# A change to a kernel

A Trainium2 kernel in raw Bass. Each change is traced through the code before it is run; then its result is given, and at the end why.

## The inputs

From the reference program:

~~~python
D_MODEL = 1024
BATCH = 1
SEQ = 256
DEPTH = 1
HEAD_DIM = 64
ATTN_HEADS = 8
ATTN_WIDTH = ATTN_HEADS * HEAD_DIM
ROPE_DIM = HEAD_DIM // 4
ROPE_THETA = 500000.0
DILATED_PATTERNS = ((128, 1), (512, 4), (2048, 16))
HG_HEADS = 4
HG_EXPAND = 128
HG_VDIM = 128
HG_KDIM = HG_HEADS * HG_EXPAND
HG_WIDTH = HG_HEADS * HG_VDIM
HG_CHUNK = 64
MIX_WIDTH = ATTN_WIDTH + HG_WIDTH
IN_SIZES = (ATTN_WIDTH, ATTN_WIDTH, ATTN_WIDTH, HG_KDIM, HG_KDIM, HG_WIDTH, HG_WIDTH)
IN_COLS = sum(IN_SIZES)
D_FF = 2816
EPS = 1e-6
NEG_INF = -1e30
DEPTH_2 = 2
CHUNK = 64
D_A = D_MODEL // 2
S5_H = 16
S5_G = D_A // S5_H
S5_P = 64
DT_MIN = 1e-3
DT_MAX = 1e-1
D_B = D_MODEL - D_A
POOL_WINDOWS = (2, 4, 8, 16)
POOL_GROUPS = len(POOL_WINDOWS)
POOL_C = D_B // POOL_GROUPS
SB_HEADS = 16
SB_HEAD_DIM = D_MODEL // SB_HEADS
SB_BLOCK = 128
N_EXPERTS = 16
N_EXPERT_GROUPS = 4
EXPERTS_PER_GROUP = N_EXPERTS // N_EXPERT_GROUPS
TOP_K = 2
D_EXPERT = 512
PLE_DIM = 256
LN_EPS = 1e-5
F32 = jnp.float32
def setup_inputs(seed=0):
    out = dict(first_inputs(seed))
    for name, value in second_inputs(seed + 1).items():
        if name != "x":
            out[name + "_2"] = value
    return out
def setup_inputs(seed=0):
    import zlib
    import numpy as np
    out = dict(_drawn_inputs(seed))
    spreads = {}
    factors = {'q_norm': 3.985,
     'k_norm': 4.227,
     's5_lambda_re_2': 64.0,
     's5_b_re_2': 3.438,
     'ffn2_norm': 3.438,
     's5_b_im_2': 6.584,
     's5_c_re_2': 2.778,
     's5_c_im_2': 3.234,
     'ln_ffn_g_2': 2.814,
     'ln_ffn_b_2': 2.954}
    for name, (base, spread) in spreads.items():
        noise = np.random.default_rng([zlib.crc32(name.encode()), seed]).standard_normal(out[name].shape)
        drawn = base * np.exp(spread * noise) if base else spread * noise
        out[name] = jnp.asarray(drawn.astype(out[name].dtype))
    for name, factor in factors.items():
        out[name] = (out[name] * factor).astype(out[name].dtype)
    return out
~~~

## The kernel

This version passes the check below. Parts that the changes do not touch are left out, as marked.

~~~python
from contextlib import ExitStack, nullcontext
import math
import numpy as np
import concourse.bass as bass
from concourse import mybir
from concourse.alu_op_type import AluOpType as ALU
F32 = mybir.dt.float32
I32 = mybir.dt.int32
F32R = mybir.dt.float32r
ACT = mybir.ActivationFunctionType
AX = mybir.AxisListType.X
T = 256
D = 1024
# ... lines 14 to 19 left out
GROUPS = 11
# ... lines 21 to 27 left out
    at, out = 0, {}
# ... lines 29 to 35 left out
class Signal:
    def __init__(self, line):
        self.line, self.value = line, {}
# ... lines 39 to 44 left out
    def mark(self, *key, by=1):
        self.line.n += by
        self.value[key] = self.line.n
        return self.line.sem, by
    def at(self, *key):
        return self.line.sem, self.value.get(key, 1)
    def now(self):
        return self.line.sem, self.line.n
# ... lines 53 to 63 left out
def build(nc, a):
    ctx = ExitStack()
    with ctx:
        base = -(-nc.sbuf_base // 512) * 512
        mem = [0]
        def place(name, at, cols, dt=F32):
# ... lines 70 to 78 left out
        XN = sb("XN", 2048)
# ... lines 80 to 108 left out
        banks = [ctx.enter_context(nc.psum_tensor(f"pb{i}", [128, 512], F32)) for i in range(8)]
# ... lines 110 to 115 left out
        def signal(name, on=None):
            return Signal(on or line(name))
        def par(name, lo=0, n=None):
            o, w = po[name]
            return PR[:, o + lo:o + lo + (w - lo if n is None else n)]
# ... lines 121 to 124 left out
        X3 = Xs[:, :].rearrange("p (t d) -> p t d", t=2)
        XN3 = XN[:, :].rearrange("p (t d) -> p t d", t=2)
        XT3 = [XHL[:, z, :, :] for z in range(2)]
# ... lines 128 to 141 left out
        plan, index, whole, first_home, experts_of = [], {}, set(), {}, []
# ... lines 143 to 208 left out
        shared = {index[("ple_gate", i), 3]: index[("ple_gate", i), 0] for i in range(2)}
# ... lines 210 to 216 left out
        for n in range(len(plan)):
            if n in at_layer:
# ... lines 219 to 222 left out
                if i == 0:
                    latest[E0 + 4:E0 + 6] = [index["w_out", 3]] * 2
                latest[ONCE:] = [done, most]
            at = first_home.get(n)
            if at is None:
# ... lines 228 to 234 left out
            if n in shared:
                at = high_home[shared[n]]
# ... lines 237 to 255 left out
        def act_split(e, c, upto):
            for n in range(c.split, min(upto + 1, len(plan))):
                if n not in whole:
                    e.wait_ge(land[home[n]], landed[n])
                    if high_gone[n] >= 0:
                        e.wait_ge(*used.at(high_gone[n]))
                    e.copy(split_of(n)[0], raw_of(n)).then_inc(*high.mark(n))
                c.split = n + 1
        def dve_split(e, c, upto):
            for n in range(c.split, min(upto + 1, len(plan))):
                if n not in whole:
                    h, l = split_of(n)
                    e.wait_ge(*high.at(n))
                    e.tensor_tensor(l, raw_of(n), h.bitcast(F32), ALU.subtract).then_inc(*low.mark(n))
# ... lines 270 to 281 left out
        def sp_stream(e):
            for n, src in enumerate(plan):
                if gone[n] >= 0:
                    e.wait_ge(*used.at(gone[n]))
                if n in in_halves:
# ... lines 287 to 291 left out
                    continue
                if home[n] == PARTED:
                    for k in range(2):
                        e.dma_start(parted[k], src[:, k * 1024:k * 1024 + 1024]).then_inc(land[home[n]], 16)
                    continue
                e.dma_start(raw_of(n), src).then_inc(land[home[n]], 16)
                if n == 0:
# ... lines 299 to 336 stand in the diff
                                        src3[:, t, (2 * kp + k) * 128:(2 * kp + k + 1) * 128], ident)
# ... lines 338 to 368 stand in the diff
            x, P = X3[:, t, h * 512:h * 512 + 512], banks[first + 2 * t + h][:, :]
            if scale_x is None:
                i = e.scalar_tensor_tensor(x, P, scale_acc, x, ALU.mult, ALU.add)
            else:
                i = e.scalar_tensor_tensor(x, x, scale_x, P, ALU.mult, ALU.add)
            i.then_inc(*x_new.mark(key, t, h))
            e.wait_ge(*x_new.now())
        def acc_done(name, last, t, h):
            return used.at(last) if t and h else acc_part.at(name, t, h)
        def pe_finish(e, name, keys, lhs, n, ready=None, first=0):
            blk = [index[key] for key in keys]
            W = [both(split_of(b), lambda x: x.rearrange("p (c n) -> p c n", c=2)) for b in blk]
            last = len(keys) - 1
            steps = [(0, h, j) for j in range(last + 1) for h in range(2)] + [(1, h, j) for h in range(2) for j in range(last + 1)]
            for t, h, j in steps:
                if t == 0 and h == 0:
                    e.wait_ge(*low.at(blk[j]))
                    if ready:
                        e.wait_ge(*ready(j))
# ... lines 388 to 393 left out
                elif j == last:
                    i.then_inc(*acc_part.mark(name, t, h))
        class FFN:
            def __init__(self, key, tag, groups, lag, HT):
# ... lines 398 to 403 left out
                self.last = index[key, "w2", groups - 1]
            def freed(self, n):
                return index[self.key, "w2", (n - self.slots) // 2]
        def order(last):
            return ((0, 0), (1, 0), (0, 1), (1, 1)) if last else ((0, 0), (0, 1), (1, 0), (1, 1))
        def up_bank(n, half):
            return banks[4 + n % 2 * 2 + half][:, :]
        def pe_ffn(e, f):
            def up(n):
                blk, W = weights(e, (f.key, "w13", n), k=8)
                W = both(W, lambda x: x.rearrange("p k (c f) -> p k c f", c=2))
                for half in range(2):
# ... lines 416 to 424 stand in the diff
                    i.then_inc(*(used.mark(blk) if half else f.gated.mark(f.key, n)))
            def down(g):
                blk, W = weights(e, (f.key, "w2", g), c=2)
                e.wait_ge(*f.h_low.at(f.key, 2 * g + 1))
# ... lines 429 to 443 left out
        def act_ffn(e, c, f, aside):
            for g in range(f.groups):
                if g in aside:
                    aside[g]()
                for n in (2 * g, 2 * g + 1):
                    blk, s = index[f.key, "w13", n], n % 4 * 256
                    for half, dst in ((0, HS), (1, HF)):
# ... lines 451 to 454 left out
                        e.copy(dst[:, s:s + 256], up_bank(n, half)[:, 256:512]).then_inc(*f.low_part.mark(f.key, n, half))
# ... lines 456 to 460 left out
                    e.copy(f.hT[0][:, n % f.slots, :], HF[:, s:s + 256]).then_inc(*f.h_high.mark(f.key, n))
                    act_split(e, c, blk + SPLIT)
                if f.lag <= g < f.groups - 1:
                    act_split(e, c, index[f.key, "w2", g - f.lag] + SPLIT)
        def dve_ffn(e, c, f, aside):
            for g in range(f.groups):
                if g in aside:
                    aside[g]()
                for n in (2 * g, 2 * g + 1):
# ... lines 470 to 478 left out
                    e.tensor_tensor(f.hT[1][:, n % f.slots, :], hf, f.hT[0][:, n % f.slots, :].bitcast(F32),
                                    ALU.subtract).then_inc(*f.h_low.mark(f.key, n))
# ... lines 481 to 483 left out
        ffns = [FFN(f"ffn{i}", f"f{i}_", GROUPS, 1, (HTh, HTl)) for i in (1, 2)]
        def pe_down(e, name, lhs3, groups, first=0, kcount=8, by=1, turn=0, free=None, between=None):
            for g in groups:
                blk, W = weights(e, (name, g), c=2)
                for c, t in order(2 * g + 2 == kcount):
                    k = 2 * g + c
                    if c and t == 0 and between:
                        between()
# ... lines 492 to 496 left out
                                both(W, lambda x: x[:, c, h * 512:h * 512 + 512]), k == 0, k == kcount - 1)
                    if k == kcount - 1 and t == 0:
                        i.then_inc(*acc_half.mark(name))
                i.then_inc(*used.mark(blk, by=by))
# ... lines 501 to 509 stand in the diff
        half_done = signal("half_done")
        def pe_tok(e, name, b0, b1, fresh=None, between=None, begun=0):
            for half in range(2):
# ... lines 513 to 520 stand in the diff
                        i.then_inc(*half_done.mark(name))
                i.then_inc(*used.mark(blk))
                if half == 0 and between:
                    between()
        def tok_done(e, name, t):
# ... lines 526 to 531 left out
        lbv = par("lb").rearrange("p (i h) -> p i h", i=2)
        lm, l0, l1, lb1, lbs = small(4), small(4), small(4), small(4), small(4)
        lb_sub, lb_exp, lb_done = signal("lb_sub"), signal("lb_exp"), signal("lb_done")
        def act_constants(e):
            e.wait_ge(l_par, 16)
            e.copy(rwh[:, 0:128], par("rw"))
            e.activation(rwh[:, 128:240], par("rw", 0, 112), ACT.Copy, scale=0.0).then_inc(*rw_high.mark())
            e.wait_ge(l_con, 16)
            e.copy(identr, ident).then_inc(*ident_done.mark())
# ... lines 541 to 543 left out
        def dve_constants(e, c):
            e.wait_ge(*rw_high.at())
            e.tensor_tensor(rwl[:, 0:128], par("rw"), rwh[:, 0:128].bitcast(F32), ALU.subtract)
            e.tensor_scalar(rwl[:, 128:240], par("rw", 0, 112), 0.0, None, ALU.mult).then_inc(*rw_low.mark())
            e.tensor_tensor(lm, lbv[:, 0, :], lbv[:, 1, :], ALU.max).then_inc(*c.chain.mark())
            e.wait_ge(*c.chain.now())
            e.tensor_tensor(l0, lbv[:, 0, :], lm, ALU.subtract)
            e.tensor_tensor(l1, lbv[:, 1, :], lm, ALU.subtract).then_inc(*lb_sub.mark())
# ... lines 552 to 577 left out
        norm_w = [par("qn"), par("kn")]
# ... lines 579 to 754 left out
        def act_mix(e, c):
# ... lines 756 to 764 left out
            e.activation(E2, G, ACT.Exp, scale=-1.0).then_inc(*g_exp.mark("E2"))
# ... lines 766 to 770 left out
            for i in range(2):
                for half in range(2):
                    act_split(e, c, index[("w_tok", i), half] + SPLIT - 1 + (half == 0))
                for t in range(2):
                    tok_done(e, ("w_tok", i), t)
                    Ph = banks[4 + 2 * i + t][:, :].rearrange("p (h d) -> p h d", h=8)
                    e.activation(q4[i][:, t, :, :], Ph, ACT.Square).then_inc(*qk_sq.mark(i, t))
# ... lines 778 to 783 left out
            def turned_qk(i, scale):
                for gp in range(2):
                    e.wait_ge(*qk_turned.at(i, gp))
                    e.activation(qkT[i][:, gp * 512:gp * 512 + 512], turned_bank(i, gp)[:, :], ACT.Copy,
                                 scale=scale).then_inc(*qkt_kept.mark(i, gp))
            def exps(h):
                p = PB[h % NP]
                e.wait_ge(*att_max.at(h))
                e.activation(p[:, 0:128], p[:, 0:128], ACT.Exp, scale=-1.0, bias=nmax[:, 2 * h:2 * h + 1],
                             accum_out=aden[:, 2 * h:2 * h + 1])
                e.activation(p[:, 128:384], p[:, 128:384], ACT.Exp, scale=-1.0, bias=nmax[:, 2 * h + 1:2 * h + 2],
                             accum_out=aden[:, 2 * h + 1:2 * h + 2]).then_inc(*att_exp.mark(h))
            def turned_p(h):
# ... lines 797 to 799 left out
                e.copy(PT[h % NP], banks[4 + h % 2][:, 0:384]).then_inc(*pt_kept.mark(h))
            def values(hp):
                e.wait_ge(*att_v.at(2 * hp + 1))
                e.copy(XT3[0][:, hp, :], banks[6 + hp % 2][:, 0:256]).then_inc(*mix_high.mark("pv", hp))
            def kept_head(h):
                e.wait_ge(*att_masked.at(h))
                e.copy(ksT[:, h * 256:h * 256 + 256], banks[h % 2][:, 256:512]).then_inc(*ks_kept.mark(h))
            def squares(tt):
                e.wait_ge(*rec_out.at(tt))
                for h in range(4):
                    hv = slice(h * 128, h * 128 + 128)
                    i = e.activation(XN3[:, tt, hv], banks[1 - tt][:, hv], ACT.Square,
                                     accum_out=rss[:, 4 * tt + h:4 * tt + h + 1])
# ... lines 813 to 816 left out
            def rec_xt():
                for hp in range(2):
                    e.wait_ge(*rec_turned.at(hp))
                    e.activation(XT3[0][:, 4 + 2 * hp:6 + 2 * hp, :], banks[1 - hp][:, :].rearrange("p (k t) -> p k t", k=2), ACT.Copy,
                                 scale=par("hgn")).then_inc(*mix_high.mark("rec", hp))
# ... lines 822 to 832 left out
            e.copy(prev[:, 0:512], banks[0][:, :]).then_inc(*state_0.mark())
# ... lines 834 to 865 left out
        def dve_mix(e, c):
# ... lines 867 to 881 left out
            e.tensor_tensor(Gt16, gl.to_broadcast([128, 16, 64]), G16, ALU.subtract).then_inc(*g_left.mark())
# ... lines 883 to 923 left out
            def values(hp):
                e.wait_ge(*mix_high.at("pv", hp))
                e.tensor_tensor(XT3[1][:, hp, :], banks[6 + hp % 2][:, 0:256], XT3[0][:, hp, :].bitcast(F32),
                                ALU.subtract).then_inc(*mix_low.mark("pv", hp))
# ... lines 928 to 958 left out
            def rec_xt():
                for hp in range(2):
# ... lines 961 to 963 left out
                    e.scalar_tensor_tensor(XT3[1][:, k, :], banks[1 - hp][:, :].rearrange("p (k t) -> p k t", k=2), par("hgn"),
                                           XT3[0][:, k, :].bitcast(F32), ALU.mult,
                                           ALU.subtract).then_inc(*mix_low.mark("rec", hp))
# ... lines 967 to 1043 left out
        def act_tables(e, c):
            e.activation(dt_, par("ldt"), ACT.Exp).then_inc(*s5_dt.mark())
# ... lines 1046 to 1049 left out
            e.activation(sh, rr, ACT.Sin, scale=0.5).then_inc(*s5_sin.mark())
        def dve_tables(e, c):
            lre, lim = par("lre"), par("lim")
# ... lines 1053 to 1059 left out
            then(e.tensor_scalar(kk, kk, MAGIC, None, ALU.subtract))
# ... lines 1061 to 1082 left out
            then(e.tensor_tensor(fim, fim, t3, ALU.subtract))
            e.tensor_tensor(fim, fim, den, ALU.mult).then_inc(*s5_f.mark())
        def act_lam(e, step):
# ... lines 1086 to 1088 left out
            else:
# ... lines 1090 to 1092 left out
                e.activation(lk_dt, lk_im, ACT.Sin, scale=0.5).then_inc(*k_sin.mark())
        def dve_lam(e, c, step):
# ... lines 1095 to 1097 left out
            if step == 0:
# ... lines 1099 to 1102 left out
                then(e.tensor_scalar(lk_t, lk_t, MAGIC, None, ALU.subtract))
# ... lines 1104 to 1112 left out
        def pool_tables(e, c):
# ... lines 1114 to 1119 left out
            def times(out, re, im, x, y, sign, view):
# ... lines 1121 to 1123 left out
                e.tensor_tensor(d, re, y, ALU.mult)
                then(e.tensor_tensor(f, im, x, ALU.mult))
                e.tensor_tensor(out[0], a, b, ALU.subtract if sign > 0 else ALU.add)
                return e.tensor_tensor(out[1], f, d, ALU.add if sign > 0 else ALU.subtract)
            def by_lane(x):
# ... lines 1129 to 1134 stand in the diff
            for l in range(1, 4):
                then(times([CW[:, l, x, :, :] for x in range(2)], CW[:, l - 1, 0, :, :], CW[:, l - 1, 1, :, :], lanes(lam_re),
                           lanes(lam_im), -1, by_lane))
            e.memset(CS5[:, :, 0, :, 0:1], 1.0)
            e.memset(CS5[:, :, 1, :, 0:1], 0.0)
# ... lines 1140 to 1143 left out
            def double():
# ... lines 1145 to 1147 left out
                e.tensor_tensor(cn, t3, t4, ALU.subtract)
# ... lines 1149 to 1153 left out
            while n < 64:
# ... lines 1155 to 1162 left out
                e.tensor_tensor(c1, a, b, ALU.subtract)
# ... lines 1164 to 1199 left out
        def pe_recent(e):
            e.wait_ge(l_sb, 16)
            e.wait_ge(*tables_done.at())
            for q in range(4):
                for x in range(2):
                    for a_ in range(4):
                        r, j = slice(32 * a_, 32 * a_ + 32), 4 * q + a_
# ... lines 1207 to 1209 left out
        def pe_inputs(e):
            e.wait_ge(*in_kept.at(1))
            for q in range(4):
                for x in range(2):
                    for n in range(4):
                        for a_ in range(4):
                            r, o_ = slice(32 * a_, 32 * a_ + 32), x * 256 + q * 64
# ... lines 1217 to 1295 left out
        def act_ssm(e, c):
            e.wait_ge(*tables_done.at())
            for n in range(2):
                e.wait_ge(*used.at(index["ab_u", n]))
                e.copy(uT[:, n * 512:n * 512 + 512], banks[n][:, :]).then_inc(*in_kept.mark(n))
# ... lines 1301 to 1303 left out
            for a_ in range(2):
                r = slice(32 * a_, 32 * a_ + 32)
                e.copy(KL[r, :, :, r], banks[2][r, :].rearrange("p (q l h) -> p l q h", q=4, l=4)).then_inc(*recent_act.mark(a_))
            act_split(e, c, index["ab_v", 0] + SPLIT)
            for t in range(2):
                tok_done(e, "ab_v", t)
                e.copy(VT3[:, t, :], banks[t][:, :]).then_inc(*v_kept.mark(t))
            act_split(e, c, index["ab_v", 1] + SPLIT)
            for gp in range(2):
                e.wait_ge(*windowed.at(gp))
                e.copy(yh[:, gp * 512:gp * 512 + 512], banks[2 + gp][:, :]).then_inc(*win_high.mark(gp))
            for g in range(4):
                if g % 2 == 0:
                    e.wait_ge(*(used.at(index["pool_w"]) if g else pool_mixed.at()))
                e.activation(XT3[0][:, 4 + g, :], banks[g // 2][:, g % 2 * 256:g % 2 * 256 + 256], ACT.Copy,
                             scale=par("ps", g, 1)).then_inc(*pool_high.mark(g))
            e.wait_ge(*rotated.at("all"))
            for q in range(4):
# ... lines 1322 to 1324 left out
                e.copy(ygs[0][:, q, :], yg3[:, q, :]).then_inc(*y_high.mark(q))
# ... lines 1326 to 1328 left out
            for mp in range(2):
# ... lines 1330 to 1333 left out
                e.copy(XT3[0][:, 2 * mp:2 * mp + 2, :], dst.rearrange("p (k t) -> p k t", k=2)).then_inc(*cat_high.mark(mp))
            act_split(e, c, index["w_glu"] + SPLIT)
        def dve_ssm(e, c):
# ... lines 1337 to 1339 left out
            def unit(a_):
# ... lines 1341 to 1358 left out
                e.tensor_tensor(s, RP[:, 0:256], RP[:, 256:512], ALU.subtract).then_inc(*state_re.mark(a_))
# ... lines 1360 to 1377 left out
            for gp in range(2):
                f = slice(gp * 512, gp * 512 + 512)
                e.wait_ge(*win_high.at(gp))
                e.tensor_tensor(yl[:, f], banks[2 + gp][:, :], yh[:, f].bitcast(F32), ALU.subtract).then_inc(*win_low.mark(gp))
# ... lines 1382 to 1385 left out
            for g in range(4):
                P = banks[g // 2]
                e.wait_ge(*pool_high.at(g | 1))
                e.scalar_tensor_tensor(XT3[1][:, 4 + g, :], P[:, g % 2 * 256:g % 2 * 256 + 256], par("ps", g, 1),
                                       XT3[0][:, 4 + g, :].bitcast(F32), ALU.mult, ALU.subtract).then_inc(*pool_low.mark(g))
            dve_split(e, c, index["w_glu"])
            for q in range(4):
                e.wait_ge(*y_high.at(q))
                e.tensor_tensor(ygs[1][:, q, :], yg3[:, q, :], ygs[0][:, q, :].bitcast(F32), ALU.subtract).then_inc(*y_low.mark(q))
            dve_split(e, c, index["w_glu"] + 3)
            for mp in range(2):
# ... lines 1397 to 1400 left out
                e.tensor_tensor(XT3[1][:, 2 * mp:2 * mp + 2, :], sg[:, f].rearrange("p (k t) -> p k t", k=2),
                                XT3[0][:, 2 * mp:2 * mp + 2, :].bitcast(F32), ALU.subtract).then_inc(*cat_low.mark(mp))
            dve_split(e, c, index["w_glu"] + SPLIT)
        def pool_ssm(e, c):
            e.wait_ge(*used.at(ffns[1].last))
# ... lines 1406 to 1420 left out
        moe_half, moe_end = ([sem(f"moe_{x}{i}") for i in range(2)] for x in ("half", "end"))
# ... lines 1422 to 1431 left out
        def dve_norm(e, c, i, add):
# ... lines 1433 to 1435 left out
            for t in range(2):
# ... lines 1437 to 1465 left out
                for h in range(2):
                    f = slice(h * 512, h * 512 + 512)
                    e.scalar_tensor_tensor(x[:, f], x[:, f], r, GB[:, 1024 + h * 512:1536 + h * 512], ALU.mult,
                                           ALU.add).then_inc(*x_new.mark("norm", i, t, h))
            e.wait_ge(*x_new.now())
# ... lines 1471 to 1479 left out
        def dve_hat(e, c, i):
# ... lines 1481 to 1494 left out
            if i == 0:
                e.tensor_scalar(X3[:, 1, 0:512], banks[2][:, :], mv2[:, 1, 0:1], r, ALU.subtract, ALU.mult).then_inc(*x_hat.mark(1, 0))
        def dve_last(e, c):
            e.wait_ge(l_g, 64)
            e.wait_ge(l_b, 64)
            for t in range(2):
# ... lines 1501 to 1504 left out
                for h in range(2):
                    x = X3[:, t, h * 512:h * 512 + 512]
                    e.wait_ge(*c.chain.at(t, h))
                    e.tensor_tensor(x, x, GB[:, 1024 + h * 512:1536 + h * 512], ALU.add).then_inc(*x_new.mark("norm", 3, t, h))
        def act_hat(e, i):
            for t, h in ((0, 0), (0, 1), (1, 0), (1, 1)):
# ... lines 1511 to 1517 left out
                e.activation(X3[:, t, h * 512:h * 512 + 512], banks[2 * t + h][:, :], ACT.Identity, bias=nm[:, t:t + 1],
                             scale=rstd[:, t:t + 1]).then_inc(*x_hat_act.mark(i, t, h))
# ... lines 1520 to 1523 left out
        def act_xt_affine(e, c):
            for i in range(8):
                if i == 4:
                    act_split(e, c, index[("sb_v", 0), 1])
                if by_act(i):
                    e.wait_ge(*turned.at("stick", i // 2))
                    e.activation(hat[i], turned_chunk(i), ACT.Identity, bias=ln_b[:, i:i + 1],
                                 scale=ln_g[:, i:i + 1]).then_inc(*hat_act.mark(i))
# ... lines 1532 to 1534 left out
                e.copy(XT3[0][:, i, :], hat[i]).then_inc(*xt_high.mark("stick", i))
        def dve_xt_affine(e, c):
            def shift(i):
                e.wait_ge(*turned.at("stick", i // 2))
                e.tensor_scalar(hat[i], turned_chunk(i), ln_g[:, i:i + 1], ln_b[:, i:i + 1], ALU.mult,
                                ALU.add).then_inc(*hat_dve.mark(i))
            for i in range(8):
# ... lines 1542 to 1551 left out
                e.wait_ge(*xt_high.at("stick", i))
                e.tensor_tensor(XT3[1][:, i, :], hat[i], XT3[0][:, i, :].bitcast(F32), ALU.subtract).then_inc(*xt_part.mark(i))
            c.split = n + 1
        def dve_affine(e, c):
            e.wait_ge(l_g, 32)
            e.wait_ge(l_b, 32)
            e.wait_ge(*turned.at("stick", 3))
# ... lines 1559 to 1668 left out
        def act_stick(e, c):
# ... lines 1670 to 1673 left out
            def values(g):
                for hp in (2 * g, 2 * g + 1):
                    e.wait_ge(*sb_o.at(hp))
                    e.copy(OT3[0][:, hp, :], values_bank(hp)[:, 0:256]).then_inc(*o_high.mark(hp))
            for v in range(2):
                for half in range(2):
                    act_split(e, c, index[("sb_v", v), half] + SPLIT - 1 + (half == 0))
                for t in range(2):
                    tok_done(e, ("sb_v", v), t)
                    e.copy(SV3[:, t, v * 512:v * 512 + 512], banks[6 * v + t][:, :]).then_inc(*sv_kept.mark(v, t))
            act_split(e, c, index[("sb_v", 1), 1] + SPLIT)
            for g in range(4):
                e.wait_ge(*used.at(index["sb_q", g]))
                e.activation(sqT[g % 2], banks[0][:, :], ACT.Copy, scale=0.125).then_inc(*sq_kept.mark(g))
# ... lines 1688 to 1698 left out
                for h in range(4 * g, 4 * g + 4):
                    e.wait_ge(*c.chain.at("abs", h))
                    e.activation(LL[h % 8], LL[h % 8], ACT.Exp, scale=-1.0).then_inc(*sb_exp.mark(h))
# ... lines 1702 to 1712 left out
        def dve_stick(e, c):
            def values(g):
                for hp in (2 * g, 2 * g + 1):
                    e.wait_ge(*o_high.at(hp))
                    e.tensor_tensor(OT3[1][:, hp, :], values_bank(hp)[:, 0:256], OT3[0][:, hp, :].bitcast(F32),
                                    ALU.subtract).then_inc(*o_low.mark(hp))
            def after(g):
                for h in range(4 * g, 4 * g + 4):
                    z = ZS[h % 12]
                    e.wait_ge(*sb_sum.at(h))
                    e.tensor_tensor(z, z, banks[4 + h % 4][:, 0:384], ALU.subtract).then_inc(*sb_after.mark(h))
# ... lines 1724 to 1783 left out
        def pe_ple_proj(e, i):
# ... lines 1785 to 1787 left out
            for t in range(2):
                for h in range(2):
                    if t and h:
                        j.then_inc(*ple_most.mark(i))
                        pe_turn(e, ("moe", i), X3, normed_x(2 * i))
                    e.wait_ge(*x_new.at(key, t, h))
# ... lines 1794 to 1797 left out
            used.value[(n,)] = used.n
        def act_ple_proj(e, i):
            e.wait_ge(*ple_most.at(i))
            for b in range(3):
                j = e.copy(ple[:, b * 512:b * 512 + 512], banks[b][:, :])
            j.then_inc(*ple_moved.mark(i))
        def act_ple_last(e, i):
            e.wait_ge(*used.at(index[("ple_proj", i), 0]))
            e.copy(ple[:, 1536:2048], banks[3][:, :]).then_inc(*ple_kept.mark(i))
        def pe_router(e, i):
            e.wait_ge(*rw_low.at())
# ... lines 1809 to 1815 stand in the diff
        def pe_logits(e, i):
            e.wait_ge(*logits_kept.at(i))
            for t in range(2):
                j = e.transpose(banks[1][:, t * 16:t * 16 + 16], LGT[0:16, t * 128:t * 128 + 128], ident[0:16, 0:16])
            j.then_inc(*logits_turned.mark(i))
        def act_logits(e, i):
            e.wait_ge(*logits.at(i))
            e.copy(LGT[0:16, :], banks[0][0:16, 0:256]).then_inc(*logits_kept.mark(i))
# ... lines 1824 to 1826 left out
        def dve_router(e, c, i):
# ... lines 1828 to 1848 left out
            then(e.tensor_tensor(sel3, sc3, par("rb").unsqueeze(1).to_broadcast([128, 2, 16]), ALU.add))
# ... lines 1850 to 1884 left out
        def pe_gather(e, P, dp, q):
            for k in range(2):
                d = slice((2 * q + k) * 128, (2 * q + k) * 128 + 128)
# ... lines 1888 to 1913 left out
        def act_before_moe(e, c, i):
# ... lines 1915 to 1918 left out
            e.copy(XNr, Xs).then_inc(*x_copied.mark(i))
# ... lines 1920 to 1925 left out
            for q, b in enumerate((0, 1, 3, 2)):
                e.wait_ge(*first_gathered.at(i, q))
                e.copy(XG[0][:, q * 512:q * 512 + 512], banks[4 + b][:, :]).then_inc(*first_kept.mark(i, q))
        def dve_before_moe(e, c, i):
# ... lines 1930 to 1936 left out
            e.tensor_tensor(gate_parts[:, :, 16:32], g3, gate_parts[:, :, 0:16].bitcast(F32),
                            ALU.subtract).then_inc(*gates_parted.mark(i))
            e.wait_ge(*x_copied.at(i))
            e.tensor_tensor(XL, Xs, XNr.bitcast(F32), ALU.subtract).then_inc(*x_low.mark(i))
# ... lines 1941 to 1987 left out
        def pe_slots(e, s):
# ... lines 1989 to 2006 left out
            def turn(p, n):
# ... lines 2008 to 2010 left out
                j.then_inc(*s.turned.mark(p, n))
            def down(p, h):
                D = down_bank(p, h)
# ... lines 2014 to 2095 left out
        def act_slots(e, c, s):
# ... lines 2097 to 2102 left out
            def kept(p, n):
                e.wait_ge(*s.turned.at(p, n))
                e.copy(HT4[p % 2][:, 2 * n:2 * n + 2, :], banks[5 + n][:, 0:256]).then_inc(*s.h_kept.mark(p, n))
            def high(p, h):
# ... lines 2107 to 2111 left out
                e.activation(Y[h][0], down_bank(p, h)[:, :], ACT.Copy, scale=slot_gate[:, p:p + 1]).then_inc(*s.y_high.mark(p, h))
            for q in (1, 3):
                e.wait_ge(*s.spread_t.at(q))
                e.copy(SG3[:, 2 * q:2 * q + 2, :], banks[q][:, :]).then_inc(*s.spread_a.mark(q))
                e.wait_ge(*s.spread_a.now())
                e.copy(banks[q][:, :], x_of_bank(q)).then_inc(*s.carried_a.mark(q))
# ... lines 2118 to 2131 left out
        def dve_slots(e, c, s):
            i = s.i
            def mul(p, n):
                e.wait_ge(*s.silu.at(p, n))
                if p:
                    e.wait_ge(*s.turned.at(p - 1, n))
# ... lines 2138 to 2141 left out
            def low(p, h):
                e.wait_ge(*s.y_high.at(p, h))
                e.scalar_tensor_tensor(Y[h][1], down_bank(p, h)[:, :], slot_gate[:, p:p + 1], Y[h][0].bitcast(F32), ALU.mult,
                                       ALU.subtract).then_inc(*s.y_low.mark(p, h))
# ... lines 2146 to 2172 left out
        def pe_dense(e, f):
# ... lines 2174 to 2211 left out
            j.then_inc(*f.turned.mark())
# ... lines 2213 to 2234 left out
        def act_dense(e, c, f):
# ... lines 2236 to 2239 left out
            for ep in range(8):
                e.wait_ge(*f.rows.at(ep))
                e.copy(GG[:, 512 * ep:512 * ep + 512], banks[4 + (ep + 1) % 4][:, :]).then_inc(*f.gates.mark(ep))
            for p in range(8):
                for n in range(2):
# ... lines 2245 to 2247 left out
                    elif p:
# ... lines 2249 to 2252 left out
        def dve_dense(e, c, f):
            e.wait_ge(*f.turned.at())
            e.tensor_copy(gT[0:16, :], banks[4][0:16, 0:256]).then_inc(*f.kept.mark())
            e.wait_ge(*f.x_turned.at())
            for kp in range(4):
                j = e.tensor_copy(XD[:, kp * 512:kp * 512 + 512], banks[kp][:, :])
# ... lines 2259 to 2294 left out
        def sp_program(e):
            for t in range(2):
                e.dma_start(X3[:, t, :], a["x"][:, t, :]).then_inc(l_x[t], 16)
            e.dma_start(CO[:, :], a["consts"]).then_inc(l_con, 16)
            sp_stream(e)
            for t in range(2):
                for h in range(2):
                    f = slice(h * 512, h * 512 + 512)
                    e.wait_ge(*x_new.at("norm", 3, t, h))
                    e.dma_start(a["out"][:, t, f], X3[:, t, f]).then_inc(l_out, 16)
            e.wait_ge(l_out, 64)
        def pe_program(e, c):
            def idle(n, P=banks[7]):
                for _ in range(n):
# ... lines 2309 to 2320 stand in the diff
            for i in range(2):
                if i:
                    idle(2, banks[7])
                    pe_turn(e, "stick", X3, hatted_x)
                    pe_stick(e)
# ... lines 2326 to 2333 left out
                used.n = counted[i][0]
                pe_dense(e, dense[i])
                assert used.n == counted[i][1]
            far(e, "pe", far_dense)
        def act_program(e, c):
            act_root(e, "ffn1")
            act_split(e, c, 0)
            e.wait_ge(l_par, 16)
            act_xt(e, "ffn1", par("n1"))
# ... lines 2343 to 2355 stand in the diff
            act_ffn(e, c, ffns[1], {1: lambda: act_lam(e, 0), 3: lambda: act_lam(e, 1)})
            act_split(e, c, ffns[1].last + 3)
            e.dma_start(b_lanes, a["s5b"].rearrange("p (c j h) -> p c j h", c=2, j=16)).then_inc(l_sb, 16)
            e.dma_start(PM, a["windows"].rearrange("p (g c t) -> p g c t", g=4, c=2)).then_inc(l_pm, 16)
            act_xt(e, "ssm", None)
            act_split(e, c, ffns[1].last + SPLIT)
            act_ssm(e, c)
            for i in range(2):
# ... lines 2364 to 2367 left out
                act_norm(e, 2 * i, lambda: act_split(e, c, index[("ple_gate", i), 0]))
                act_ple_proj(e, i)
                act_xt(e, ("moe", i), None)
# ... lines 2371 to 2375 left out
                if i == 0:
                    act_split(e, c, index[("sb_v", 0), 0])
                act_hat(e, i)
            far(e, "act", lambda i: act_dense(e, c, dense[i]))
# ... lines 2380 to 2397 stand in the diff
            dve_split(e, c, ffns[1].last + 2)
            for t in range(2):
                for h in range(2):
                    dve_add(e, "ffn2", t, h, acc_done("ffn2", ffns[1].last, t, h), None, 0.5)
            dve_xt(e, "ssm", None)
            dve_split(e, c, ffns[1].last + SPLIT)
            dve_ssm(e, c)
            for i in range(2):
# ... lines 2406 to 2410 left out
                dve_xt(e, ("moe", i), None)
# ... lines 2412 to 2494 left out
    for n, key in (("bre", "s5_b_re_2"), ("bim", "s5_b_im_2")):
# ... lines 2496 to 2502 left out
    for key in ("s5_c_re_2", "s5_c_im_2"):
# ... lines 2504 to 2510 left out
    for key in ("s5_b_re_2", "s5_b_im_2"):
# ... lines 2512 to 2563 left out
~~~

## The check

Each version is built for the chip and then run in the instruction-level simulator with its race detector on. The run must end, and the outputs must be finite and agree with the reference within bounds. A version can fail by a data race, a semaphore race, a deadlock, NaN or inf, wrong values, a read of memory that it has not written, or a refusal by the build. The simulator fills memory that was never written with NaN and refuses most reads of bytes that still belong to an earlier tile.

## Change 1, to the kernel above

~~~diff
--- before.py
+++ after.py
@@ -299,38 +299,49 @@
                     e.dma_start(PR[:, :], a["params"]).then_inc(l_par, 16)
         l_x, l_con, l_par, l_cm, l_out = [sem("l_x0"), sem("l_x1")], sem("l_con"), sem("l_par"), sem("l_cm"), sem("l_out")
         rs, ss = small(2), small(4)
-        squares, root, xn = signal("squares"), signal("root"), signal("xn")
+        squares, act_squares, root, xn = signal("squares"), signal("act_squares"), signal("root"), signal("xn")
         ROOT_D = 32.0
+        BANK_BY_BANK = (0, 2, 1, 3, 4, 6, 5, 7)
         assert ROOT_D * ROOT_D == D
         turned, xt_high, xt_low, x_new = signal("turned"), signal("xt_high"), signal("xt_low"), signal("x_new")
-        def dve_rms(e, c, key, add):
+        def dve_rms(e, c, key, add, shared):
             for t in range(2):
                 r = rs[:, t:t + 1]
                 for h in range(2):
                     f = slice(h * 512, h * 512 + 512)
                     add(t, h)
-                    i = e.tensor_tensor_reduce(XN3[:, t, f], X3[:, t, f], X3[:, t, f], 1.0, 0.0 if h else 1e-6 * D, ALU.mult, ALU.add,
+                    if shared and t and h == 0:
+                        continue
+                    i = e.tensor_tensor_reduce(XN3[:, t, f], X3[:, t, f], X3[:, t, f], 1.0, 1e-6 * D if h else 0.0, ALU.mult, ALU.add,
                                                ss[:, 2 * t + h:2 * t + h + 1])
                 i.then_inc(*squares.mark(key, t))
                 e.wait_ge(*root.at(key, t))
                 e.reciprocal(r, r).then_inc(*c.chain.mark())
                 e.wait_ge(*c.chain.now())
-                for h in range(2):
-                    f = slice(h * 512, h * 512 + 512)
-                    e.tensor_scalar(XN3[:, t, f], X3[:, t, f], r, ROOT_D, ALU.mult, ALU.mult).then_inc(*xn.mark(key, t, h))
-        def act_root(e, key, between=None):
+                pieces = 4 if t else 2
+                n = D // pieces
+                for q in range(pieces):
+                    f = slice(q * n, q * n + n)
+                    e.tensor_scalar(XN3[:, t, f], X3[:, t, f], r, ROOT_D, ALU.mult, ALU.mult).then_inc(*xn.mark(key, t, q * 4 // pieces))
+                    if t == 0:
+                        xn.value[key, t, 2 * q + 1] = xn.n
+        def act_root(e, key, shared=None):
             for t in range(2):
+                if t and shared:
+                    e.wait_ge(*x_new.at(shared, 1, 0))
+                    e.activation(XN3[:, 1, 0:512], X3[:, 1, 0:512], ACT.Square, accum_out=ss[:, 2:3]).then_inc(*act_squares.mark(key))
+                    e.wait_ge(*act_squares.now())
                 r = rs[:, t:t + 1]
                 e.wait_ge(*squares.at(key, t))
                 e.activation(r, ss[:, 2 * t:2 * t + 1], ACT.Sqrt, bias=ss[:, 2 * t + 1:2 * t + 2]).then_inc(*root.mark(key, t))
-                if t == 0 and between:
-                    between()
-        def pe_turn(e, key, src3, ready, between=None, into=(4, 5, 6, 7)):
+        def pe_turn(e, key, src3, ready, between=None, into=(4, 5, 6, 7), fine=False):
             for t in range(2):
                 if t and between:
                     between()
                 for kp in range(4):
-                    if kp % 2 == 0:
+                    if fine:
+                        e.wait_ge(*ready(t, kp))
+                    elif kp % 2 == 0:
                         e.wait_ge(*ready(t, kp // 2))
                     for k in range(2):
                         i = e.transpose(banks[into[kp]][:, k * 256 + t * 128:k * 256 + t * 128 + 128],
@@ -338,31 +349,32 @@
                     if t:
                         i.then_inc(*turned.mark(key, kp))
         def act_xt(e, key, weight, into=(4, 5, 6, 7)):
+            if weight is not None:
+                for i in BANK_BY_BANK:
+                    e.wait_ge(*turned.at(key, i // 2))
+                    if i % 2:
+                        e.wait_ge(*xt_low.at(key, i - 1))
+                    e.activation(XT3[0][:, i, :], banks[into[i // 2]][:, i % 2 * 256:i % 2 * 256 + 256], ACT.Copy,
+                                 scale=weight[:, i:i + 1]).then_inc(*xt_high.mark(key, i))
+                return
             for kp in range(4):
                 P = banks[into[kp]]
                 e.wait_ge(*turned.at(key, kp))
-                if weight is None:
-                    e.copy(XT3[0][:, 2 * kp:2 * kp + 2, :], P.rearrange("p (k t) -> p k t", k=2)).then_inc(*xt_high.mark(key, kp, 0))
-                else:
-                    for k in range(2):
-                        i = 2 * kp + k
-                        e.activation(XT3[0][:, i, :], P[:, k * 256:k * 256 + 256], ACT.Copy,
-                                     scale=weight[:, i:i + 1]).then_inc(*xt_high.mark(key, kp, k))
+                e.copy(XT3[0][:, 2 * kp:2 * kp + 2, :], P.rearrange("p (k t) -> p k t", k=2)).then_inc(*xt_high.mark(key, kp))
         def dve_xt(e, key, weight, into=(4, 5, 6, 7)):
+            if weight is not None:
+                for i in BANK_BY_BANK:
+                    e.wait_ge(*xt_high.at(key, i))
+                    e.scalar_tensor_tensor(XT3[1][:, i, :], banks[into[i // 2]][:, i % 2 * 256:i % 2 * 256 + 256], weight[:, i:i + 1],
+                                           XT3[0][:, i, :].bitcast(F32), ALU.mult, ALU.subtract).then_inc(*xt_low.mark(key, i))
+                return
             for kp in range(4):
                 P = banks[into[kp]]
-                if weight is None:
-                    k = slice(2 * kp, 2 * kp + 2)
-                    e.wait_ge(*xt_high.at(key, kp, 0))
-                    e.tensor_tensor(XT3[1][:, k, :], P.rearrange("p (k t) -> p k t", k=2), XT3[0][:, k, :].bitcast(F32),
-                                    ALU.subtract).then_inc(*xt_low.mark(key, kp))
-                else:
-                    e.wait_ge(*xt_high.at(key, kp, 1))
-                    for k in range(2):
-                        i = 2 * kp + k
-                        r = e.scalar_tensor_tensor(XT3[1][:, i, :], P[:, k * 256:k * 256 + 256], weight[:, i:i + 1],
-                                                   XT3[0][:, i, :].bitcast(F32), ALU.mult, ALU.subtract)
-                    r.then_inc(*xt_low.mark(key, kp))
+                k = slice(2 * kp, 2 * kp + 2)
+                e.wait_ge(*xt_high.at(key, kp))
+                e.tensor_tensor(XT3[1][:, k, :], P.rearrange("p (k t) -> p k t", k=2), XT3[0][:, k, :].bitcast(F32),
+                                ALU.subtract).then_inc(*xt_low.mark(key, 2 * kp))
+                xt_low.value[key, 2 * kp + 1] = xt_low.n
         acc_half, acc_part = signal("acc_half"), signal("acc_part")
         def dve_add(e, key, t, h, ready, scale_x, scale_acc, first=0):
             e.wait_ge(*ready)
@@ -416,9 +428,9 @@
                     if n >= 2:
                         e.wait_ge(*f.summed.at(f.key, n - 2, half))
                     P = up_bank(n, half)
-                    for k in range(8):
-                        if n == 0 and half == 0 and k % 2 == 0:
-                            e.wait_ge(*xt_low.at(f.key, k // 2))
+                    for k in BANK_BY_BANK:
+                        if n == 0 and half == 0:
+                            e.wait_ge(*xt_low.at(f.key, k))
                         mm(e, P, W[0][:, k, half, :], XTb[:, k * 512:k * 512 + 512], k == 0, False)
                     for k in range(8):
                         i = mm(e, P[:, 0:256], W[1][:, k, half, :], XT3[0][:, k, :], False, k == 7)
@@ -501,9 +513,9 @@
         def pe_proj(e, key, rhs3, P, fresh=None):
             blk, W = weights(e, key, k=8)
             for c in range(2):
-                for k in range(8):
-                    if fresh and c == 0 and k % 2 == 0:
-                        e.wait_ge(*xt_low.at(fresh, k // 2))
+                for k in BANK_BY_BANK:
+                    if fresh and c == 0:
+                        e.wait_ge(*xt_low.at(fresh, k))
                     i = mm3(e, P[:, c * 256:c * 256 + 256], both(W, lambda x: x[:, k, c * 128:c * 128 + 128]),
                             both(rhs3, lambda x: x[:, k, :]), k == 0, k == 7)
             i.then_inc(*used.mark(blk))
@@ -513,8 +525,8 @@
                 blk, W = weights(e, (name, half), k=4)
                 for t, b in ((0, b0), (1, b1)):
                     for k in range(begun if half == 0 and t == 0 else 0, 4):
-                        if fresh and t == 0 and k % 2 == 0:
-                            e.wait_ge(*xt_low.at(fresh, 2 * half + k // 2))
+                        if fresh and t == 0:
+                            e.wait_ge(*xt_low.at(fresh, 4 * half + k))
                         i = mm3(e, banks[b][:, :], both(XT3, lambda x: x[:, 4 * half + k, t * 128:t * 128 + 128]),
                                 both(W, lambda x: x[:, k, :]), half == 0 and k == 0, half == 1 and k == 3)
                     if half == 1 and t == 0:
@@ -1129,6 +1141,7 @@
                 return x.rearrange("p (j h) -> p j h", j=16)
             e.wait_ge(*s5_f.at())
             e.wait_ge(l_cm, 16)
+            e.wait_ge(*xt_low.at("ffn2", 7))
             then(times([CW[:, 0, x, :, :] for x in range(2)], by_lane(c_raw[:, 0:512]), by_lane(c_raw[:, 512:1024]), lanes(fre),
                        lanes(fim), 1, by_lane))
             then(e.tensor_scalar(CW[:, 0, 1, :, :], CW[:, 0, 1, :, :], -1.0, None, ALU.mult))
@@ -1809,7 +1822,7 @@
             e.wait_ge(*ple_moved.at(i))
             for k in range(8):
                 if k % 2 == 0:
-                    e.wait_ge(*xt_low.at(("moe", i), k // 2))
+                    e.wait_ge(*xt_low.at(("moe", i), k))
                 j = mm3(e, banks[0][:, 0:256], [x[:, 16 * k:16 * k + 128] for x in (rwh, rwl)], both(XT3, lambda x: x[:, k, :]),
                         k == 0, k == 7)
             j.then_inc(*logits.mark(i))
@@ -2309,12 +2322,12 @@
                     mm(e, P[:, :], ident, CO[:, 0:512], True, True)
             counted = []
             e.wait_ge(l_con, 16)
-            pe_turn(e, "ffn1", XN3, lambda t, h: xn.at("ffn1", t, h))
+            pe_turn(e, "ffn1", XN3, lambda t, q: xn.at("ffn1", t, q), fine=True)
             idle(2, banks[3])
             pe_ffn(e, ffns[0])
-            pe_turn(e, "mix", XN3, lambda t, h: xn.at("mix", t, h), lambda: idle(2, banks[0]))
+            pe_turn(e, "mix", XN3, lambda t, q: xn.at("mix", t, q), lambda: idle(2, banks[0]), fine=True)
             pe_mix(e)
-            pe_turn(e, "ffn2", XN3, lambda t, h: xn.at("ffn2", t, h), lambda: idle(2, banks[0]), (6, 7, 2, 3))
+            pe_turn(e, "ffn2", XN3, lambda t, q: xn.at("ffn2", t, q), lambda: idle(2, banks[0]), (6, 7, 2, 3), fine=True)
             pe_ffn(e, ffns[1])
             pe_turn(e, "ssm", X3, lambda t, h: x_new.at("ffn2", t, h))
             pe_ssm(e)
@@ -2343,13 +2356,13 @@
             act_split(e, c, SPLIT - 1)
             act_ffn(e, c, ffns[0], {1: lambda: (act_constants(e), act_tables(e, c))})
             act_split(e, c, ffns[0].last + 2)
-            act_root(e, "mix", lambda: act_split(e, c, ffns[0].last + 3))
+            act_root(e, "mix", "ffn1")
             act_xt(e, "mix", par("nm"))
             act_split(e, c, ffns[0].last + SPLIT)
             act_mix(e, c)
             e.dma_start(c_raw, a["s5c"]).then_inc(l_cm, 16)
             act_split(e, c, index["w_out", 3] + 2)
-            act_root(e, "ffn2", lambda: act_split(e, c, index["w_out", 3] + 3))
+            act_root(e, "ffn2", "mix")
             act_xt(e, "ffn2", par("n2"), (6, 7, 2, 3))
             act_split(e, c, index["w_out", 3] + SPLIT)
             e.dma_start(XN[:, 0:1536], a["s5k"]).then_inc(l_k, 16)
@@ -2380,18 +2393,18 @@
         def dve_program(e, c):
             def add(key, name, last, scale_x, scale_acc, first=0):
                 return lambda t, h: dve_add(e, key, t, h, acc_done(name, last, t, h), scale_x, scale_acc, first)
-            dve_rms(e, c, "ffn1", lambda t, h: e.wait_ge(l_x[t], 16))
+            dve_rms(e, c, "ffn1", lambda t, h: e.wait_ge(l_x[t], 16), False)
             dve_split(e, c, 0)
             dve_xt(e, "ffn1", par("n1"))
             dve_split(e, c, SPLIT - 1)
             dve_ffn(e, c, ffns[0], {1: lambda: (dve_constants(e, c), dve_tables(e, c))})
             dve_split(e, c, ffns[0].last + 2)
-            dve_rms(e, c, "mix", add("ffn1", "ffn1", ffns[0].last, None, 0.5))
+            dve_rms(e, c, "mix", add("ffn1", "ffn1", ffns[0].last, None, 0.5), True)
             dve_xt(e, "mix", par("nm"))
             dve_split(e, c, ffns[0].last + SPLIT)
             dve_mix(e, c)
             dve_split(e, c, index["w_out", 3] + 2)
-            dve_rms(e, c, "ffn2", add("mix", "w_out", index["w_out", 3], None, 1.0, 2))
+            dve_rms(e, c, "ffn2", add("mix", "w_out", index["w_out", 3], None, 1.0, 2), True)
             dve_xt(e, "ffn2", par("n2"), (6, 7, 2, 3))
             dve_split(e, c, index["w_out", 3] + SPLIT)
             dve_ffn(e, c, ffns[1], {2: lambda: dve_lam(e, c, 0), 4: lambda: dve_lam(e, c, 1)})
~~~

### Trace

1. Hunks in order.
 - `dve_rms`: with `shared`, the t=1 h=0 square leaves DVE. The epsilon seed moves to h=1. `xn` is marked per piece.
 - `act_root`: takes that square, writing `XN3[:, 1, 0:512]` and `ss[:, 2:3]`, with new signal `act_squares`. The `between` splits go.
 - `pe_turn`: `fine` waits per `kp`.
 - `act_xt`/`dve_xt`: weighted chunks run in `BANK_BY_BANK` order, with `xt_high`/`xt_low` per chunk. The unweighted form is re-keyed.
 - `pe_ffn`, `pe_proj`, `pe_tok`: wait per chunk, the first two in the new order.
 - `pool_tables`: one more wait, `xt_low.at("ffn2", 7)`.
 - `pe_router`: re-keyed.
 - The PE, ACT and DVE programs: call sites changed.

2. Square sum. Does the epsilon still count once per row? The seeds are `1e-6 * D if h else 0.0`, so ss column 2t+1 carries 0.001024 and column 2t carries none. On the shared path column 2 is ACT's `accum_out`. The root is Sqrt of column 2t with column 2t+1 as bias, so the sum is whole. `squares.mark(key, 1)` hangs on the h=1 reduce, the last value of `i`. ACT waits for its own accumulator through `act_squares.now()`.

3. New ACT write of `XN3[:, 1, 0:512]`. It follows `x_new.at(shared, 1, 0)`. `add("ffn1", ...)` and `add("mix", ...)` mark x_new under "ffn1" and "mix", the names passed as `shared`. DVE's later `tensor_scalar` over those columns follows `root.at(key, 1)`, which ACT raises after its square. For "mix", the earlier transposes out of XN were covered when ACT waited on `turned` for "ffn1". Can this lock? ACT posts root 0 before waiting for x_new (1, 0), and DVE produces x_new (1, 0) after root 0. No cycle.

4. xn keys. At t=0 there are two pieces: q=0 marks index 0 and copies its value to 1; q=1 marks 2 and copies to 3. At t=1 there are four pieces of 256 columns, marking 0, 1, 2, 3. `pe_turn` reads columns kp*256 to kp*256+255. At t=0, kp=1 lies in piece 0 (0:512); at t=1, kp=3 is piece 3 (768:1024). Every transpose sees its piece written.

5. ACT against DVE in the weighted transfers. ACT goes 0, 2, then 1 after xt_low(0), 3 after xt_low(2), 4, 6, then 5 after xt_low(4), 7 after xt_low(6). DVE follows each xt_high in the same order. While DVE reads chunk 0 in the first bank, ACT is on chunk 2 in the second; ACT returns to the first bank only after DVE has finished chunk 0. While DVE reads chunk 2, ACT may take chunk 1, in the other bank. Chunks 4 and 6 are in the third and fourth banks. These two engines never share a bank and there is no cycle.

6. Counters of the unweighted form. `dve_xt` marks (key, 2*kp) and stores the same number at 2*kp+1. `pe_router` asks at k = 0, 2, 4, 6, and `pe_proj` with `fresh` asks all eight. All are defined. Start and stop flags still fit: `BANK_BY_BANK` begins with 0 and ends with 7.

7. PE against the two readers of the turned banks. The old wait at k=0 was xt_low for pair 0, raised after chunks 0 and 1 had both been read. The new wait is `e.wait_ge(*xt_low.at(f.key, k))` with k=0, raised after chunk 0 alone. Is the bank that PE then writes already free? `up_bank(n, half)` gives `banks[4 + n % 2 * 2 + half]`, so n=0, half=0 is `banks[4]`.

8. For ffn1, `pe_turn(e, "ffn1", XN3, ..., fine=True)` and `act_xt(e, "ffn1", par("n1"))` use the default `into=(4, 5, 6, 7)`. Pair 0 therefore sits in `banks[4]`: chunk 0 in columns 0 to 255, chunk 1 in columns 256 to 511. The first matmul is `mm(e, P, W[0][:, 0, 0, :], XTb[:, 0:512], True, False)`, and P is the whole of `banks[4]`, 512 fp32 columns. It overwrites columns 256 to 511.

9. What orders chunk 1's readers with that matmul? Let xt_low(0) have value v. ACT's read of chunk 1 waits for `turned` pair 0 and for v, and comes after its chunk 2. PE's matmul waits for v, and for weight block 0, whose low part DVE makes in `dve_split(e, c, 0)` before `dve_xt`. Both may go once v is reached. DVE's read of chunk 1 waits for xt_high(1) and follows its chunk 2, so it is later still: xt_low(1) is v+2. PE waits for xt_low(2), v+1, only at its second matmul and for v+2 only at its third. Nothing makes the first matmul wait for either chunk 1 read.

10. Could a line between close it? `pe_ffn`'s `up` runs from `weights` through the `half` loop to this matmul; the `n >= 2` wait on `summed` does not apply at n=0. `idle(2, banks[3])` touches another bank and waits for no reader. The Trainium skill's PSUM page says the hardware neither arbitrates nor stalls when TensorE writes a bank and quadrant that ScalarE or VectorE is reading; it raises a collision. Chunk 1 may also be replaced by a partial product.

11. Remaining places, briefly. In ffn2 the turned banks are 6, 7, 2, 3, so `banks[4]` is not among them and bank 6 is first written at n=1, after all eight waits. The bank given to `pe_proj` in the mix stage is on lines left out. The Pool wait names index 7, which `dve_xt` marks for "ffn2"; an added wait takes no order away. The dropped ACT splits are caught up by the later `act_split` to SPLIT.

12. Weighing. The square, the xn pieces and the ACT/DVE alternation hold. The finer xt_low also served as the release of `banks[4]`, and now it releases after half the bank has been read. The matmul and the chunk 1 reads are unordered on every schedule, in the first FFN, ahead of anything else found. The race detector is expected to report this first; wrong values would only be its consequence.

Verdict before the run: it fails with a data race (chance of passing: 4 in 100).

### Result

The version failed with a data race.

~~~text
PsumBankConflict: PSUM bank conflict (core 0): PE WRITE(pb4) and the earlier Activation READ(pb4) both use PSUM bank 4, partitions 0-31, and nothing orders them: the earlier instruction is Activation instruction #6 and engine PE is only synchronized with Activation instructions through #4.
Prior Instruction I-10333 : ACT Activation wait:S[xt_low]>=1 out=[dt.float32r@XTb_54_set+512:[[4096, 128], [1, 256]]] in=[dt.float32@pb4_set+256:[[512, 128], [1, 256]], 0, dt.float32@PR_55_set+1025:[[1401, 128], [1, 1]], 0] func=ActivationFunctionType.Copy  update:S[xt_high]++1
Current Instruction I-862 :  PE Matmult wait:S[xt_low]>=1 out=[dt.float32@pb4_set:[[512, 128], [1, 512]]] in=[dt.float32r@XTb_54_set:[[4096, 128], [1, 512]], dt.float32r@halves_50_set+16384:[[24576, 128], [1, 128]]] start_tensor_calc=True stop_tensor_calc=False tile_size=(128, 128) tile_position=(0, 0) 
~~~

## Trying a fix

Step 9 found it. PE's write of pb4 and ACT's read at pb4+256 both wait for xt_low>=1, and PE is synchronized with Activation only through #4, not #6. The first matmul must wait for index 1. `pe_proj` and `pe_tok` copy the slip; whether their banks are exposed rests on left-out lines.

~~~diff
--- before.py
+++ after.py
@@ -431,5 +431,5 @@
                     for k in BANK_BY_BANK:
                         if n == 0 and half == 0:
-                            e.wait_ge(*xt_low.at(f.key, k))
+                            e.wait_ge(*xt_low.at(f.key, max(k, 1)))
                         mm(e, P, W[0][:, k, half, :], XTb[:, k * 512:k * 512 + 512], k == 0, False)
                     for k in range(8):
@@ -516,5 +516,5 @@
                 for k in BANK_BY_BANK:
                     if fresh and c == 0:
-                        e.wait_ge(*xt_low.at(fresh, k))
+                        e.wait_ge(*xt_low.at(fresh, max(k, 1)))
                     i = mm3(e, P[:, c * 256:c * 256 + 256], both(W, lambda x: x[:, k, c * 128:c * 128 + 128]),
                             both(rhs3, lambda x: x[:, k, :]), k == 0, k == 7)
@@ -527,5 +527,5 @@
                     for k in range(begun if half == 0 and t == 0 else 0, 4):
                         if fresh and t == 0:
-                            e.wait_ge(*xt_low.at(fresh, 4 * half + k))
+                            e.wait_ge(*xt_low.at(fresh, max(4 * half + k, 1)))
                         i = mm3(e, banks[b][:, :], both(XT3, lambda x: x[:, 4 * half + k, t * 128:t * 128 + 128]),
                                 both(W, lambda x: x[:, k, :]), half == 0 and k == 0, half == 1 and k == 3)
~~~

The weighted `dve_xt` marks 0, 2, 1, so index 1 means that DVE has read chunks 0 and 1, and its own wait on xt_high(1) covers ACT's read. Unweighted stages store one value for both indices. Neither reader needs PE's matmul, so no cycle arises. The remaining risk is a fault in left-out mix or stick lines, or in the XN reuse, that the first conflict hid. Chance of passing: 84 in 100.

The patched version passed the check.

The run confirms that waiting for index 1 frees `banks[4]` in time, though not on a chip, where the patched version was not run. It is a cure. It gives up the overlap of the first matmul with the reads of chunks 2 and 1, also in ffn2, where `banks[4]` holds no chunk and the wait is surplus. The hunks in `pe_proj` and `pe_tok` guess at left-out banks; no run tested them alone.

## Why change 1 failed

A TensorE write into a PSUM bank has to be ordered after every earlier read that another engine makes in the same bank and quadrants, by its own wait or by another path; a wait for the data that the write needs is not enough by itself. Before the change one mark per pair, raised after both chunks had been read, did both jobs. By the Trainium skill's PSUM page, a TensorE write meeting a read in one bank and quadrant raises an error and can corrupt data, so a run on a chip could fail too, where the two overlap in time.

The trace in hindsight. The forecast before the run was right, by the right cause. Steps 7 to 9 decided it, and they hold: the release value, the bank and the missing order.

Step 11 left the mix stage's `pe_proj` bank open as a left-out line. The passing run does not settle it, because the patched version strengthens that wait as well. It does keep what steps 2 to 6 describe unchanged: the root split, the xn pieces and the ACT/DVE alternation. The collision on a chip was not run.

To carry over. When a semaphore raised once per PSUM bank is made finer, check whether its first wait also released that bank for a writer: here the matmul overwrites `banks[4]` after one of its two chunks has been read.
